# A change to a kernel

A Trainium2 kernel in raw Bass for eight cores. Each change is traced through the code before it is run; then its result is given, and at the end why.

## The inputs

From the reference program:

~~~python
D_MODEL = 1024
BATCH = 8
SEQ = 2048
DEPTH = 1
D_MIX = D_MODEL
CONV_DIM = D_MIX // 2
CONV_KSIZE = 3
SB_HEADS = 8
SB_HEAD_DIM = 64
SB_DIM = SB_HEADS * SB_HEAD_DIM
Q_BLOCK = 128
D_FF = 4 * D_MODEL
N_MOD = 6
EPS = 1e-6
IN_SPLITS = (CONV_DIM, 2 * CONV_DIM, 3 * CONV_DIM,
             3 * CONV_DIM + SB_DIM, 3 * CONV_DIM + 2 * SB_DIM)
D_IN = 3 * CONV_DIM + 3 * SB_DIM
def setup_inputs(seed: int = 0) -> dict:
    key = jax.random.key(seed)
    ks = jax.random.split(key, 20)
    f32 = jnp.float32
    nrm = lambda k, shape, s: jax.random.normal(k, shape, f32) * s
    return {
        "x": nrm(ks[0], (BATCH, SEQ, D_MODEL), 1.0),
        "c": nrm(ks[1], (BATCH, D_MODEL), 1.0),
        "w_ada": nrm(ks[2], (D_MODEL, N_MOD * D_MODEL), D_MODEL ** -0.5),
        "b_ada": nrm(ks[3], (N_MOD * D_MODEL,), 0.01),
        "norm1_g": 1.0 + nrm(ks[4], (D_MODEL,), 0.02),
        "w_in": nrm(ks[5], (D_MODEL, D_IN), D_MODEL ** -0.5),
        "conv_w": nrm(ks[6], (CONV_KSIZE, CONV_DIM), CONV_KSIZE ** -0.5),
        "q_norm_g": 1.0 + nrm(ks[7], (SB_HEAD_DIM,), 0.02),
        "k_norm_g": 1.0 + nrm(ks[8], (SB_HEAD_DIM,), 0.02),
        "conv_out_g": 1.0 + nrm(ks[9], (CONV_DIM,), 0.02),
        "attn_out_g": 1.0 + nrm(ks[10], (SB_DIM,), 0.02),
        "w_out": nrm(ks[11], (D_MIX, D_MODEL), D_MIX ** -0.5),
        "norm2_g": 1.0 + nrm(ks[12], (D_MODEL,), 0.02),
        "w_ff1": nrm(ks[13], (D_MODEL, D_FF), D_MODEL ** -0.5),
        "w_ff2": nrm(ks[14], (D_FF, D_MODEL), D_FF ** -0.5),
    }
~~~

## The kernel

This version passes the check below. Parts that the changes do not touch are left out, as marked.

~~~python
import numpy as np
import ml_dtypes
import concourse.bass as bass
import concourse.mybir as mybir
from contextlib import ExitStack
from concourse.bass_utils import run_bass_kernel_spmd
F32 = mybir.dt.float32
BF16 = mybir.dt.bfloat16
AF = mybir.ActivationFunctionType
ALU = mybir.AluOpType
S = 2048
D = 1024
DIN = 3072
DFF = 4096
EPS = 1e-6
KB = 1024
NV = 96
V_C, V_BADA, V_G1, V_G2, V_CONV, V_GQ, V_GK, V_GMIX = 0, 8, 56, 64, 72, 84, 85, 86
C_ID, C_TRI, C_COMP, C_BLK, C_ONES, C_NEGM = 0, 128, 256, 384, 512, 640
SM_MODT = 0
SM_A1, SM_S1, SM_A2, SM_S2 = 48, 56, 64, 72
SM_SC32 = 80
SM_SS1, SM_RS1, SM_SS2, SM_RS2 = 88, 104, 120, 136
SM_SSM, SM_RSM = 152, 184
SM_HALO = 216
SM_C64, SM_EPS = 224, 225
NTT = 4
UNITS = []
# ... lines 29 to 32 left out
NU = len(UNITS)
COMPS = [sum(1 for u in UNITS[:n] if u[2] > 0) for n in range(NU + 1)]
LASTU = [n for n, u in enumerate(UNITS) if u[2] == 0]
def qlo_of(n):
    i, c, kb = UNITS[n]
    return max(0, kb - 4 * i) * 128
FSTEPS = [(0, 0), (1, 0), (2, 0), (3, 0)] + [(q, t) for q in (3, 0, 1, 2) for t in (1, 2, 3)]
HALVES = ("Q", "V", "C", "F1", "F2")
ADA_HEAD = (2, 0, 3, 1)
ADA_MID = (6, 7, 8, 9, 4, 5, 11, 10)
GATE = (4, 5, 10, 11)
TURN1 = ()
TURN2 = (1, 2, 3)
def on_act(task):
    k = task[0]
    if k == "T":
        return task[1] == 0 and (task[2] > 3 or task[2] % 2 == 0)
    if k == "N":
        return task[1] > 0 and task[2] % 2 == 0
    if k == "F1":
        return task[1] >= 4
    return False
def apart(task):
    return task[0] == "Q" and task[1] == 0 and task[2] < 7
def group(task):
    return task[:-1] if task[0] in HALVES else task
def filler():
    conv = lambda t: [("C", t, j, p, h) for j in range(4) for p in range(3) for h in range(2)]
    norm = lambda t: [("T", t, kc) for kc in range(8)] if t not in TURN1 else []
    qk = lambda t, m: [("Q", t, m, 0), ("Q", t, m, 1), ("Q", t, 4 + m, 0), ("Q", t, 4 + m, 1)]
    val = lambda t, m: [("V", t, m, 0), ("V", t, m, 1)]
    out = lambda t: [("O", t, tbi, fh, p) for tbi in range(4) for fh in range(2) for p in range(2)]
    norm2 = lambda t: [("N", t, kc) for kc in range(8)] if t not in TURN2 else []
    f1 = lambda s: [("F1", s, ffc, h) for ffc in range(8) for h in range(2)]
    f2 = lambda s: [("F2", s, tbi, fh, h) for tbi in range(4) for fh in range(2) for h in range(2)]
    def weave(a, b, n):
        return [x for i in range(max(len(a), len(b)) // n + 1) for x in a[i * n:i * n + n] + b[i * n:i * n + n]]
    q = norm(0) + [("A", ci) for ci in ADA_HEAD]
    q += [("Q", 0, m, h) for h in range(2) for m in range(7)] + [("Q", 0, 7, h) for h in range(2)]
    for m in (3, 2, 1, 0):
        q += val(0, m)
    q += norm(1)
    qkv = lambda t: [x for m in range(4) for x in qk(t, m) + val(t, m)]
    q += weave(qkv(1), conv(0)[:12], 6) + conv(0)[12:] + [("A", 6)] + norm(2) + [("A", 7)]
    q += weave(qkv(2), conv(1)[:12], 6) + conv(1)[12:] + [("A", 8), ("A", 9)] + norm(3)
    q3 = weave(qkv(3), conv(2)[:6], 6)
    q += q3[:20] + [("A", 4)] + q3[20:] + [("A", 5)] + conv(2)[6:] + [("A", 11)] + conv(3)[:CUT] + out(0) + conv(3)[CUT:] + [("A", 10)] + norm2(0)
    for s in range(4):
        q += f1(s) + f2(s)
    q += out(1) + out(2) + norm2(1) + out(3) + f1(4) + norm2(2) + f2(4) + f1(5) + norm2(3)
    q += f2(5) + f1(6)
    for s in range(7, 16):
        q += f1(s) + f2(s - 1)
    q += f2(15)
    return q
MM = 0.2155
DMA_RATE = 0.34
DMA_LATER = 0.25
TAIL = {"PA": 0.163 + 0.152, "PD": 0.163 + 0.106, "PP": 0.0, "AP": 0.1 + 0.144, "AD": 0.1 + 0.102, "AA": 0.1 + 0.2, "DP": 0.085 + 0.146, "DA": 0.085 + 0.146, "DD": 0.085 + 0.105,
        "PM": 0.3, "AM": 0.3, "DM": 0.2, "MP": 0.0, "MA": 0.0, "MD": 0.0, "MM": 0.0}
SWITCH = {("f", "v"): 0.094, ("v", "s"): 0.121, ("s", "f"): 0.104, ("v", "f"): 0.104, ("f", "s"): 0.1, ("s", "v"): 0.1}
def modes(t):
    if t[0] != "PB":
        return "ff"
    n = t[1]
    first = "v" if avs_of(n) else "s"
    if n >= NU:
        return first + "v"
    return first + ("f" if UNITS[n][2] >= 4 * UNITS[n][0] and not MASK else "s")
def took(e, t):
# ... lines 103 to 130 left out
        return 0.26
    if k == "VY":
        return 0.6
    if k == "VS":
        return 0.345
    if k == "C":
        return (0.6, 0.68, 1.2)[t[3]]
    if k == "CT":
        return (0.39, 0.73, 0.66)[t[3]]
    if k == "F1":
        return 0.61 if on_act(t) else 1.41
    if k == "A":
        return 0.61 if t[1] in GATE else (0.4 if t[1] < 2 else 0.09)
    return {"X": 1.14, "XN": 0.665, "T": 0.455, "TM": 0.25, "QB": 0.665, "V": 0.6, "SC": 0.08, "SA": 0.08, "AF": 0.3, "W": 1.2, "O": 0.67, "NS": 1.15, "NN": 0.67,
            "N": 0.455, "F2": 1.41}[k]
PAIR = True
NA = 3
MASK = False
FIRST8 = ("V", 0, 0, 1)
LATE1 = None
LATE2 = 0
QFIRST = 2
ALIAS = False
def avs_of(n):
    if not PAIR:
        return [n - 3] if 3 <= n < NU + 3 else []
    return [u for u in (n - 4, n - 3) if 0 <= u < NU] if n % 2 == 0 else []
def pb_of(u):
    return next(n for n in range(u + 3, u + 5) if u in avs_of(n))
PB_END = max(pb_of(u) for u in range(NU)) + 1
def held_for(t):
    k = t[0]
    if k == "C" and t[3] == 2:
        return 0.7
    if k in ("F1", "F2"):
        return 0.7
    return None
def evictor(g):
    k = g[0]
    if k == "Q":
        return "D", ("QB",) + g[1:]
    if k == "QB" or on_act(g):
        return "A", g
    return "D", g
HOLD = 0.0
AGE_A, AGE_D, AGE_S = 0, 0.5, 16
LOOK = 25
CUT = 24
def plan():
    q = filler()
    U = lambda i, c, kb: UNITS.index((i, c, kb))
    ops, first = {}, {}
    def op(e, t, *pre):
        ops[(e, t)] = [x for x in pre if x is not None]
    Q = ("Q", "V", "C")
# ... lines 186 to 191 left out
    tile_ops = lambda t, kinds: [("P", x) for x in q if x[0] in kinds and x[1] == t and x[-1] == 1]
    for x in q:
# ... lines 194 to 253 left out
                    op("D", ("NS", t, tbi), ("D", x), *tile_ops(2, Q), ("P", ("C", 3, 3, 0, 1)))
# ... lines 255 to 261 left out
        if k == "F1":
# ... lines 263 to 266 left out
            else:
# ... lines 268 to 270 left out
                ops[("P", x)] += [("A" if on_act(("N", t, kc)) else "D", ("N", t, kc)) for kc in range(4, 8)]
                if on_act(g):
                    op("A", g, ("P", x), ("D", f1[n - 2]), ("M", ("out", 0)), ("A", f1[n - 1]) if on_act(f1[n - 1]) else None)
                op("D", g, ("A", g) if on_act(g) else ("P", x), ("P", ("F2", s - 2, 3, 1, 1)) if s >= 2 else None, ("D", f1[n - 1]) if n else None)
        if k == "F2":
            s, tbi, fh, h = x[1:]
            if h == 0:
                op("P", x, ("M", ("w2", s if s < 4 else -1, FSTEPS[s][0])), *[("D", ("F1", s, f)) for f in range(8)])
            else:
                op("D", x[:-1], ("P", x), ("D", ("A", 10)), ("D", ("A", 11)))
    for t in TURN1:
        for kc in range(8):
            op("D", ("TM", t, kc), *[("M", ("turn1", t, b)) for b in range(4)])
    for t in TURN2:
        for kc in range(8):
            op("A" if on_act(("N", t, kc)) else "D", ("N", t, kc), *[("M", ("turn2", t, b)) for b in range(4)])
    for t in range(4):
        for b in range(4):
            op("D" if t else "A", ("X", t, b), ("M", ("x", t, b)), (("M", ("turn1", t - 1, b)) if t - 1 in TURN1 else ("P", ("T", t - 1, 7))) if t else None)
            op("D", ("XN", t, b), ("A", ("XR", t, b // 2)))
        for p in range(2):
            op("A", ("XR", t, p), ("D" if t else "A", ("X", t, 2 * p)), ("D" if t else "A", ("X", t, 2 * p + 1)))
        op("A", ("RS", t), ("D", ("SC", t, 3)), ("D", ("SA", t, 3)))
        for p in range(2):
            op("A", ("NR", t, p), *[("A" if t else "D", ("NS", t, b)) for b in (2 * p, 2 * p + 1)])
        for b in range(4):
            op("D", ("NN", t, b), ("A", ("NR", t, b // 2)), (("M", ("turn2", t - 1, b)) if t - 1 in TURN2 else ("P", ("N", t - 1, 7))) if t else None, ("M", ("out", 0)) if t else None)
    op("D", ("AF",), *[("D", ("A", c)) for c in (6, 7, 8, 9)])
    for kc in range(8):
        op("D", ("W", kc), ("M", ("wo", kc)), ("D", ("A", 4)), ("D", ("A", 5)), *tile_ops(3, ("Q",)))
    for n, (i, c, kb) in enumerate(UNITS):
        op("P", ("PA", n), ("A", ("AL", n)), ("A", ("AR", n - 1)) if n else None, ("P", ("PA", n - 1)) if n else None)
        op("P", ("PB", n), ("A", ("AU", n - 1)) if n else None, ("D", ("QB", i, c)), ("D", ("QB", i, 4 + c)), ("P", ("PB", n - 1)) if n else None)
        op("A", ("AU", n), ("P", ("PB", n)), ("D", ("VA", n - 4)) if n >= 4 else None)
        if MASK and kb >= 4 * i:
            op("D", ("VM", n), ("A", ("AU", n)))
        op("A", ("AL", n), ("A", ("AU", n)) if not MASK or kb < 4 * i else ("D", ("VM", n)), ("P", ("PA", n - 2)) if n >= 3 else None)
        op("A", ("AR", n), ("P", ("PA", n)), ("D", ("VA", n - 2)) if n >= 2 else None)
        op("D", ("VA", n), ("A", ("AR", n)), ("P", ("PB", pb_of(n - NA))) if n >= NA else None)
        if kb == 0:
# ... lines 311 to 326 left out
    def move(queue, name, mb, *pre):
        op("M", name, *pre)
        dma[queue].append((name, mb))
# ... lines 330 to 338 left out
            move("S", ("turn1", t, b), 0.0, ("D", ("XN", t, b)), *tile_ops(t - 2, Q))
# ... lines 340 to 343 left out
        move("S", ("wo", kc), 0.5, ("D", ("W", kc - 4)) if kc >= 4 else None, *(tile_ops(3, ("V",)) if kc < 4 else []))
    move("S", ("g2b",), 0.5, ("D", ("QB", 3, 7)))
    move("S", ("x1", 0), 2.0, ("D", ("W", 7)), *tile_ops(2, Q))
# ... lines 347 to 382 left out
    after, left = {}, {}
# ... lines 384 to 396 left out
    user, bank, free = {}, {}, {}
    group_open = [None]
    mode = ["f"]
    seq = [0]
    def done(o, at):
        fin[o] = at
        for s in after.get(o, []):
            left[s] -= 1
            if left[s] == 0:
                admit(s)
    def admit(o):
        ready[o] = max([fin[p] + TAIL[p[0] + o[0]] for p in ops[o]] + [0.0])
        if o[0] in open_:
            open_[o[0]].append(o)
# ... lines 411 to 417 left out
    def banks():
        if ("P", FIRST8) not in fin:
            return range(8)
        out = [5, 6, 7]
        if ("A", ("AU", NU - 1)) in fin:
            out = [0, 1] + out
        if ("A", ("AR", NU - 1)) in fin:
            out = [2, 3] + out
        if ("D", ("VY", 15)) in fin:
            out = [4] + out
        return sorted(out)
    INF = 1e9
# ... lines 430 to 482 left out
        def key(o):
            x = o[1]
            if x[0] in att:
                return (ready[o] - (AGE_A if e == "A" else AGE_D), att[x[0]], x[1])
            if x[0] in ("Q", "QB", "QE"):
                return (ready[o] - QFIRST, 4, 0)
            if x[0] in slow and e == "D" and (x[0] != "XN" or x[1] != 1):
                return (ready[o] + AGE_S, 9, 0)
            return (ready[o], 5, 0)
# ... lines 492 to 567 left out
ORDER, BANK, FREE = plan()
def count():
    fill, aev, vev = {}, {}, {}
    nf = na = nv = 0
    for x in ORDER["P"]:
        if x[0] in ("PA", "PB") or x[0] in HALVES and x[-1] == 0:
            continue
        nf += 1
        fill[group(x)] = nf
    for x in ORDER["A"]:
        if x[0] in ("AU", "AL", "AR"):
            continue
        na += 2 if x[0] in ("XR", "RS", "NR") else 1
        aev[x] = na
    for x in ORDER["D"]:
        k = x[0]
        if k in ("VA", "VY", "VS"):
            continue
        if k == "C":
            nv += (1, 2, 2)[x[3]]
        elif k == "CT":
            nv += (1, 2, 1)[x[3]]
        elif k == "F1":
            nv += 1 if on_act(x) else 2
        else:
            nv += 2 if k in ("AF", "F2") else 1
        vev[x] = nv
    return fill, aev, vev
FILL, AEV, VEV = count()
ARENA = 207872
A_AT = [94, 96, 199]
EARLY = {group(x) for x in ORDER["P"][:ORDER["P"].index(("PB", 0))] if x[0] != "PA" and BANK[group(x)] < 5}
assert all(BANK[group(x)] > 4 for x in ORDER["P"][ORDER["P"].index(("PB", 0)):ORDER["P"].index(("PB", NU - 1))] if x[0] not in ("PA", "PB"))
def build(nc):
    di = lambda n, s, d: nc.dram_tensor(n, s, d, kind="ExternalInput").ap()
    x_d = di("x", [S, D], F32)
    vecs_d = di("vecs", [128, NV], F32)
    cbf_d = di("cbf", [128, 768], BF16)
    bada_d = di("b_ada", [6 * D], F32)
    wada_d = di("w_ada", [12 * 128, 4096], F32)
    win_d = di("w_in", [6 * 128, 4096], F32)
    wout_d = di("w_out", [D, D], F32)
    wff1_d = di("w_ff1", [8 * 128, 4096], F32)
    wff2_d = di("w_ff2", [8 * 128, 4096], F32)
    out_d = nc.dram_tensor("out", [S, D], F32, kind="ExternalOutput").ap()
    es = ExitStack()
    sb = lambda n, s, d: es.enter_context(nc.sbuf_tensor(n, s, d))
    sem = lambda n: es.enter_context(nc.semaphore(n))
    AR = sb("arena", [128, ARENA // 2], BF16)
# ... lines 617 to 621 left out
    PS = [es.enter_context(nc.psum_tensor("ps%d" % i, [128, 1024], F32)) for i in range(4)]
    def bank(b):
        return PS[b // 2][:, (b % 2) * 512:(b % 2) * 512 + 512]
    def bank_bf(b):
        return PS[b // 2][:, (b % 2) * 512:(b % 2) * 512 + 256].bitcast(BF16)
    def pair(k):
        return PS[k][:].rearrange("p (a b) -> p a b", b=512)
    def view(kb, shape, dt):
        off = int(kb * KB)
        n = 1
        for d_ in shape[1:]:
            n *= d_
        a = AR[:, off // 2:(off + n * (4 if dt == F32 else 2)) // 2]
        if dt == F32:
            a = a.bitcast(F32)
        if len(shape) == 3:
            a = a.rearrange("p (a b) -> p a b", b=shape[2])
        return a
    sm = lambda o, n=1: small[:, o:o + n]
    ident = cbf[:, C_ID:C_ID + 128]
    TRI = cbf[:, C_TRI:C_TRI + 128]
    COMP = cbf[:, C_COMP:C_COMP + 128]
    BLK = cbf[:, C_BLK:C_BLK + 128]
    ONES = cbf[:, C_ONES:C_ONES + 128]
    NEGM = cbf[:, C_NEGM:C_NEGM + 128]
# ... lines 647 to 655 left out
    WIN_AT = {3: 106, 4: 114, 5: 122, 1: 130, 2: 138, 0: 146}
    win = [view(WIN_AT[f], [128, 8, 512], BF16) for f in range(6)]
    hT = [view(154 + 8 * i, [128, 8, 512], BF16) for i in range(2)]
    xn = view(170, [128, 4, D], BF16)
# ... lines 660 to 668 left out
    XS_AT = [[40, 44, 48, 52], [56, 60, 64, 68], [48, 52, 64, 68], [48, 52, 64, 68]]
    xs = [[view(o, [128, D], F32) for o in row] for row in XS_AT]
# ... lines 671 to 673 left out
    gate2_b = view(194, [128, D], F32)
    RING_AT = [122, 186, 130, 138, 40, 48, 56, 64]
    ring = [view(o, [128, 4, 1024], BF16) for o in RING_AT]
    X1_AT = [[170, 174, 154, 158], [0, 4, 8, 12], [16, 20, 24, 28], [72, 76, 80, 84]]
    x1 = [[view(o, [128, D], F32) for o in row] for row in X1_AT]
# ... lines 679 to 682 left out
    gT = [view(o, [128, 8, 512], BF16) for o in (178, 146)]
    tmpf = view(201, [128, 512], F32)
    r32 = [view(o, [128, 512], F32) for o in (154, 156)]
    ZP, BP, OB = pair(0), pair(1), 4
    ld_cbf, ld_vecs, ld_g1b, ld_g2b, st_out, st_out0 = [sem(n) for n in ("ld_cbf", "ld_vecs", "ld_g1b", "ld_g2b", "st_out", "st_out0")]
    ld_wah = [sem("ld_wah%d" % i) for i in range(4)]
    ld_wa = sem("ld_wa")
    ld_xs = [[sem("ld_xs%d_%d" % (t, b)) for b in range(4)] for t in range(4)]
# ... lines 691 to 698 left out
    p_fill, a_ev, v_ev = [sem(n) for n in ("p_fill", "a_ev", "v_ev")]
# ... lines 700 to 705 left out
    HEAD_V = max(VEV[evictor(g)[1]] for g in EARLY if evictor(g)[0] == "D")
    HEAD_A = max(AEV[evictor(g)[1]] for g in EARLY if evictor(g)[0] == "A")
    spot = {x: n for n, x in enumerate(ORDER["D"])}
    assert max(spot[g] for g in QBS) == spot[QBS[-1]] == spot[("QB", 3, 7)]
    assert [x for x in ORDER["A"] if x[0] == "QB"] == QBS and [x for x in ORDER["D"] if x[0] == "QB"] == QBS
    assert [x for x in ORDER["A"] if x[0] == "Q"] == [("Q",) + g[1:] for g in QBS]
    def ring_of(s):
        if s < 4:
            return 0, s + 1
        return {3: (0, 4), 0: (4, 1), 1: (0, 5), 2: (4, 2)}[FSTEPS[s][0]]
    @block.sync
    def _(sp):
        for b in range(2):
            sp.dma_start(out=xs[0][b], in_=x_d[b * 128:(b + 1) * 128, :]).then_inc(ld_xs[0][b], 16)
        sp.dma_start(out=vecs[:], in_=vecs_d).then_inc(ld_vecs, 16)
        for b in range(2, 4):
            sp.dma_start(out=xs[0][b], in_=x_d[b * 128:(b + 1) * 128, :]).then_inc(ld_xs[0][b], 16)
        sp.dma_start(out=cbf[:], in_=cbf_d).then_inc(ld_cbf, 16)
        for t in (2, 3):
            for b in range(4):
                tb = 4 * t + b
                sp.wait_ge(v_ev, VEV[("XN", 2, b)] if t == 3 else max(VEV[("XN", t1, b1)] for t1 in range(2) for b1 in range(4)))
                sp.dma_start(out=xs[t][b], in_=x_d[tb * 128:(tb + 1) * 128, :]).then_inc(ld_xs[t][b], 16)
        for t in TURN1:
            sp.wait_ge(p_fill, last_of(("Q", "V", "C"), (t - 2,)))
            for b in range(4):
                sp.wait_ge(v_ev, VEV[("XN", t, b)])
                sp.dma_start(out=hT[t % 2][:, :, b * 128:(b + 1) * 128], in_=xn[:, b, :], transpose=True).then_inc(ld_turn1[t][b], 16)
        if 3 in TURN1:
            for b in range(4):
# ... lines 736 to 738 left out
        sp.dma_start(out=g1b, in_=bada_d[2 * D:3 * D].partition_broadcast(128)).then_inc(ld_g1b, 16)
        sp.dma_start(out=wo32[0], in_=wout_d[0:128, :]).then_inc(ld_wo[0], 16)
        sp.wait_ge(v_ev, max(VEV[("XN", 3, b)] for b in range(4)))
        sp.dma_start(out=wo32[1], in_=wout_d[128:256, :]).then_inc(ld_wo[1], 16)
# ... lines 743 to 748 left out
        sp.wait_ge(v_ev, VEV[("QB", 3, 7)])
        sp.dma_start(out=gate2_b, in_=bada_d[5 * D:6 * D].partition_broadcast(128)).then_inc(ld_g2b, 16)
        sp.wait_ge(v_ev, VEV[("W", 7)])
        sp.wait_ge(p_fill, last_of(("Q", "V", "C"), (2,)))
        for b in range(4):
            sp.dma_start(out=x1[0][b], in_=x_d[b * 128:(b + 1) * 128, :]).then_inc(ld_x1[0], 16)
        for t in range(1, 4):
            if t == 1:
# ... lines 757 to 759 left out
                sp.wait_ge(ld_ring[1], 16 * 4)
            if t == 3:
                sp.wait_ge(v_a, NU)
            sp.dma_start(out=x1_all[t], in_=x_d[t * 512:(t + 1) * 512, :].rearrange("(b p) n -> p b n", p=128)).then_inc(ld_x1[t], 16)
        for tbi in range(4):
            sp.wait_ge(v_ev, VEV[("F2", 3, tbi, 1)])
            sp.dma_start(out=out_d[tbi * 128:(tbi + 1) * 128, :], in_=x1[0][tbi]).then_inc(st_out0, 16)
        for t in TURN2:
            sp.wait_ge(p_o, NU)
            for b in range(4):
                sp.wait_ge(v_ev, VEV[("NN", t, b)])
                sp.dma_start(out=h2T[t][:, :, b * 128:(b + 1) * 128], in_=xn2[t][:, b, :], transpose=True).then_inc(ld_turn2[t][b], 16)
        for t in range(1, 4):
            for tbi in range(4):
                if (t, tbi) == (3, 3):
                    break
                sp.wait_ge(v_ev, VEV[("F2", 12 + t, tbi, 1)])
                sp.dma_start(out=out_d[t * 512 + tbi * 128:t * 512 + (tbi + 1) * 128, :], in_=x1[t][tbi]).then_inc(st_out, 16)
        for fh in range(2):
            sp.wait_ge(v_ev, VEV[("F2", 15, 3, fh)])
            sp.dma_start(out=out_d[S - 128:S, fh * 512:fh * 512 + 512], in_=x1[3][3][:, fh * 512:fh * 512 + 512]).then_inc(st_out, 16)
        sp.wait_ge(st_out0, 16 * 4)
        sp.wait_ge(st_out, 16 * 13)
    @block.gpsimd
    def _(pool):
        flat = lambda v: v.rearrange("p a b -> p (a b)")
        def ada_src(ci):
            return wada_d[ci * 128:(ci + 1) * 128, :]
        def win_load(f):
            pool.dma_start(out=flat(win[f]), in_=win_d[f * 128:(f + 1) * 128, :]).then_inc(ld_win[f], 16)
        def win_half(f, h, landed):
            pool.dma_start(out=flat(win[f])[:, 2048 * h:2048 * h + 2048], in_=win_d[f * 128:(f + 1) * 128, 2048 * h:2048 * h + 2048]).then_inc(landed, 16)
        def w1_load(q, h, slot):
            pool.dma_start(out=flat(ring[slot]), in_=wff1_d[(2 * q + h) * 128:(2 * q + h + 1) * 128, :]).then_inc(ld_ring[slot], 16)
        def w2_load(q, h, slot):
            pool.dma_start(out=flat(ring[slot]), in_=wff2_d[(2 * q + h) * 128:(2 * q + h + 1) * 128, :]).then_inc(ld_ring[slot], 16)
        for ci in ADA_HEAD:
            if ci == ADA_HEAD[0]:
                pool.wait_ge(ld_xs[0][1], 16)
            pool.dma_start(out=flat(wa_head[ci]), in_=ada_src(ci)).then_inc(ld_wah[ci], 16)
            if ci == ADA_HEAD[1]:
# ... lines 801 to 805 left out
        for b in range(4):
            pool.dma_start(out=xs[1][b], in_=x_d[(4 + b) * 128:(5 + b) * 128, :]).then_inc(ld_xs[1][b], 16)
        for f in (1, 2, 0):
            win_load(f)
# ... lines 810 to 823 left out
        for q in range(1, 4):
            pool.wait_ge(p_fill, FILL[("F1", q - 1, 7)])
            w1_load(q, 0, 0)
            w1_load(q, 1, 1)
            pool.wait_ge(p_fill, FILL[("F2", q - 1, 3, 1)])
            w2_load(q, 0, 2)
            w2_load(q, 1, 3)
# ... lines 831 to 838 left out
        for q, s, base in ((1, 6, 0), (2, 9, 4)):
            pool.wait_ge(p_fill, FILL[("F1", s, 7)])
            w1_load(q, 0, base)
            w1_load(q, 1, base + 1)
            pool.wait_ge(p_fill, FILL[("F2", s, 3, 1)])
            w2_load(q, 0, base + 2)
            w2_load(q, 1, base + 3)
    @block.tensor
    def _(pe):
        def bank_free(g):
            p = FREE[g]
            if p is None:
                return
            if p[0] == "ATT":
                if p[1] < 2:
                    pe.wait_ge(a_u, NU)
                elif p[1] < 4:
                    pe.wait_ge(a_r, NU)
                else:
                    pe.wait_ge(v_ya, 16)
            elif p[0] == "QB" or p[0] in ("T", "N", "F1") and on_act(p):
                pe.wait_ge(a_ev, AEV[p])
            elif p[0] == "Q":
                pe.wait_ge(v_ev, VEV[("QB",) + p[1:]])
            else:
                after = {"F2": 1, "F1": 1}.get(p[0], 0)
                if p[0] == "C":
                    after = (0, 0, 1)[p[3]]
                pe.wait_ge(v_ev, VEV[p] - after)
        def h_ready(t, hs=(0, 1)):
            if t:
                pe.wait_ge(v_ev, max(VEV[("TM" if t in TURN1 else "T", t, kc)] for h in hs for kc in range(4 * h, 4 * h + 4)))
            else:
                if 0 in hs:
                    pe.wait_ge(v_ev, max(VEV[("T", 0, kc)] for kc in (1, 3)))
                    pe.wait_ge(a_ev, max(AEV[("T", 0, kc)] for kc in (0, 2)))
                if 1 in hs:
                    pe.wait_ge(v_ev, max(VEV[("TM", 0, kc)] for kc in range(4, 8)))
        def fill(task):
# ... lines 878 to 908 left out
            if k == "QB":
                t, it = task[1:]
                bank_free(task)
                pe.wait_ge(a_ev, AEV[("Q", t, it)])
                pe.matmul(bank(BANK[task]), lhsT=BLK, rhs=sq[QBS.index(task) % 2], start=True, stop=True).then_inc(p_fill, 1)
            if k == "V":
# ... lines 915 to 988 left out
            if k == "F1":
# ... lines 990 to 993 left out
                if h == 0:
                    bank_free(g)
                pe.wait_ge(v_ev, max(VEV[("N", t, kc)] for kc in range(4 * h, 4 * h + 4) if not on_act(("N", t, kc))))
                if t:
                    pe.wait_ge(a_ev, max(AEV[("N", t, kc)] for kc in range(4 * h, 4 * h + 4, 2)))
                pe.wait_ge(ld_ring[base + h], 16 * loads)
                for kc in range(4 * h, 4 * h + 4):
                    last = pe.matmul(bank(BANK[g]), lhsT=ring[base + h][:, kc % 4, ffc * 128:(ffc + 1) * 128], rhs=h2T[t][:, kc, :], start=kc == 0, stop=kc == 7)
                if h == 1:
                    last.then_inc(p_fill, 1)
            if k == "F2":
                s, tbi, fh, h = task[1:]
                g = task[:-1]
                base, loads = ring_of(s)
                if h == 0:
                    bank_free(g)
                    pe.wait_ge(v_ev, max(VEV[("F1", s, f)] for f in range(8)))
                pe.wait_ge(ld_ring[base + 2 + h], 16 * loads)
                for ffc in range(4 * h, 4 * h + 4):
                    last = pe.matmul(bank(BANK[g]), lhsT=gT[s % 2][:, ffc, tbi * 128:(tbi + 1) * 128], rhs=ring[base + 2 + h][:, ffc % 4, fh * 512:(fh + 1) * 512], start=ffc == 0, stop=ffc == 7)
                if h == 1:
                    last.then_inc(p_fill, 1)
        def remainders(n):
            qlo = qlo_of(n)
            start = UNITS[n][2] == 4 * UNITS[n][0] + 3
            if n and UNITS[n - 1][2] > 0:
                qp = qlo_of(n - 1)
                pe.wait_ge(a_r, n)
                for h in range(2):
                    last = pe.matmul(BP[:, h, qp:512], lhsT=COMP, rhs=sp_v[(n - 1) % 3][:, h, qp:512], start=False, stop=False, skip_group_check=True)
                last.then_inc(p_comp, 1)
            elif n:
                pe.wait_ge(a_r, n)
            pe.wait_ge(a_sp, n + 1)
            for h in range(2):
                last = pe.matmul(BP[:, h, qlo:512], lhsT=TRI, rhs=sp_v[n % 3][:, h, qlo:512], start=start, stop=False, skip_group_check=True)
            last.then_inc(p_b, 1)
# ... lines 1031 to 1044 left out
        def scores(n):
# ... lines 1046 to 1059 left out
                for h in range(2):
                    last = pe.matmul(ZP[:, h, qlo:qlo + 128], lhsT=ident, rhs=NEGM, start=False, stop=True, skip_group_check=True)
            last.then_inc(p_z, 1)
        for x in ORDER["P"]:
            if x[0] == "PA":
                remainders(x[1])
            elif x[0] == "PB":
                for u in avs_of(x[1]):
                    weighted(u)
                if x[1] < NU:
                    scores(x[1])
            else:
                fill(x)
    @block.scalar
    def _(act):
        def part(task):
            k = task[0]
            if k == "X":
                b = task[2]
                act.wait_ge(ld_xs[0][b], 16)
                act.activation(out=xn[:, b, :], in_=xs[0][b], func=AF.Square, accum_out=sm(SM_SS1 + b), scale=float(D) ** -0.5).then_inc(a_ev, 1)
            if k == "XR":
                t, p = task[1:]
                e, col = AEV[task], 4 * t + 2 * p
                if t == 0:
                    act.wait_ge(a_ev, max(AEV[("X", t, b)] for b in range(2 * p, 2 * p + 2)))
                else:
                    act.wait_ge(v_ev, max(VEV[("X", t, b)] for b in range(2 * p, 2 * p + 2)))
                act.activation(out=sm(SM_SS1 + col, 2), in_=sm(SM_SS1 + col, 2), func=AF.Ln, bias=sm(SM_EPS)).then_inc(a_ev, 1)
                act.wait_ge(a_ev, e - 1)
                act.activation(out=sm(SM_RS1 + col, 2), in_=sm(SM_SS1 + col, 2), func=AF.Exp, scale=-0.5).then_inc(a_ev, 1)
            if k == "T":
                t, kc = task[1:]
                act.wait_ge(p_fill, FILL[task])
                if kc > 3:
                    act.activation(out=hT[0][:, kc, :], in_=bank_bf(BANK[task]), func=AF.Identity).then_inc(a_ev, 1)
                else:
                    act.wait_ge(v_mod1, 2)
                    act.activation(out=hT[0][:, kc, :], in_=bank_bf(BANK[task]), func=AF.Identity, scale=sm(SM_A1 + kc), bias=sm(SM_S1 + kc)).then_inc(a_ev, 1)
            if k == "Q":
                t, it = task[1:3]
                n = QBS.index(("QB", t, it))
                if n >= 2:
                    act.wait_ge(p_fill, FILL[QBS[n - 2]])
                act.wait_ge(p_fill, FILL[task])
                act.activation(out=sq[n % 2], in_=bank(BANK[task]), func=AF.Square).then_inc(a_ev, 1)
            if k == "QB":
                n = QBS.index(task)
                if n >= 2:
                    act.wait_ge(v_ev, VEV[QBS[n - 2]])
                act.wait_ge(p_fill, FILL[task])
                act.activation(out=rin[n % 2], in_=bank(BANK[task]), func=AF.Ln, bias=sm(SM_C64)).then_inc(a_ev, 1)
            if k == "QE":
                n = QBS.index(("QB",) + task[1:])
                act.wait_ge(a_ev, AEV[QBS[n]])
                act.activation(out=rin[n % 2], in_=rin[n % 2], func=AF.Exp, scale=-0.5).then_inc(a_ev, 1)
            if k == "RS":
                t = task[1]
                e = AEV[task]
                act.wait_ge(v_ev, VEV[("SC", t, 3)])
                act.wait_ge(v_ev, VEV[("SA", t, 3)])
                act.activation(out=sm(SM_SSM + 8 * t, 8), in_=sm(SM_SSM + 8 * t, 8), func=AF.Ln, scale=1.0 / 512, bias=sm(SM_EPS)).then_inc(a_ev, 1)
                act.wait_ge(a_ev, e - 1)
                act.activation(out=sm(SM_RSM + 8 * t, 8), in_=sm(SM_SSM + 8 * t, 8), func=AF.Exp, scale=-0.5).then_inc(a_ev, 1)
            if k == "NS":
                t, tbi = task[1:]
                act.wait_ge(v_ev, VEV[("O", t, tbi, 1, 1)])
                act.wait_ge(p_fill, FILL[("F1", 3, 7)])
                if t > 1:
                    act.wait_ge(a_ev, AEV[("NS", t - 1, tbi)])
                act.activation(out=junk2[:, tbi, :], in_=x1[t][tbi], func=AF.Square, accum_out=sm(SM_SS2 + 4 * t + tbi), scale=float(D) ** -0.5).then_inc(a_ev, 1)
            if k == "NR":
                t, p = task[1:]
                e, col = AEV[task], 4 * t + 2 * p
                if t:
                    act.wait_ge(a_ev, max(AEV[("NS", t, b)] for b in (2 * p, 2 * p + 1)))
                else:
                    act.wait_ge(v_ev, max(VEV[("NS", t, b)] for b in (2 * p, 2 * p + 1)))
                act.activation(out=sm(SM_SS2 + col, 2), in_=sm(SM_SS2 + col, 2), func=AF.Ln, bias=sm(SM_EPS)).then_inc(a_ev, 1)
                act.wait_ge(a_ev, e - 1)
                act.activation(out=sm(SM_RS2 + col, 2), in_=sm(SM_SS2 + col, 2), func=AF.Exp, scale=-0.5).then_inc(a_ev, 1)
            if k == "N":
                t, kc = task[1:]
# ... lines 1143 to 1146 left out
                else:
                    act.wait_ge(p_fill, FILL[task])
                    if t == 3:
                        act.wait_ge(v_a, NU)
                act.activation(out=h2T[t][:, kc, :], in_=h2T[t][:, kc, :] if t in TURN2 else bank_bf(BANK[task]), func=AF.Identity, scale=sm(SM_A2 + kc), bias=sm(SM_S2 + kc)).then_inc(a_ev, 1)
            if k == "F1":
                n = F1S.index(task)
                act.wait_ge(st_out0, 16 * 4)
                act.wait_ge(v_ev, VEV[F1S[n - 2]])
                act.wait_ge(p_fill, FILL[task])
                act.activation(out=r32[n % 2], in_=bank(BANK[task]), func=AF.Relu).then_inc(a_ev, 1)
        act.wait_ge(ld_vecs, 16)
        act.activation(out=sm(SM_SC32, 8), in_=vecs[:, V_C:V_C + 8], func=AF.Silu).then_inc(a_sc, 1)
        act.wait_ge(v_const, 4)
        for x in ORDER["A"]:
            if x[0] == "AU":
# ... lines 1163 to 1166 left out
                act.wait_ge(p_z, n + 1)
                act.activation(out=u_v[n % 4][:, :, qlo:512], in_=ZP[:, :, qlo:512], func=AF.Exp, scale=8.0).then_inc(a_u, 1)
            elif x[0] == "AL":
                n = x[1]
# ... lines 1171 to 1174 left out
                act.wait_ge(a_u, n + 1)
                act.activation(out=sp_v[n % 3][:, :, qlo:512], in_=u_v[n % 4][:, :, qlo:512], func=AF.Ln, bias=1.0).then_inc(a_sp, 1)
            elif x[0] == "AR":
                n = x[1]
# ... lines 1179 to 1181 left out
                act.wait_ge(p_b, n + 1)
                act.activation(out=r_v[n % 2][:, :, qlo:512], in_=BP[:, :, qlo:512], func=AF.Exp, scale=-1.0).then_inc(a_r, 1)
            else:
                part(x)
    @block.vector
    def _(dve):
        cw = lambda j, k: vecs[:, V_CONV + 3 * j + k:V_CONV + 3 * j + k + 1]
        def part(task):
            k = task[0]
            if k == "X":
# ... lines 1192 to 1194 left out
                else:
                    dve.wait_ge(p_fill, FILL[("T", t - 1, 7)])
                dve.wait_ge(ld_xs[t][b], 16)
                dve.scalar_tensor_tensor(out=xn[:, b, :], in0=xs[t][b], scalar=1.0 / D, in1=xs[t][b], op0=ALU.mult, op1=ALU.mult, accum_out=sm(SM_SS1 + 4 * t + b)).then_inc(v_ev, 1)
            if k == "XN":
                t, b = task[1:]
                dve.wait_ge(a_ev, AEV[("XR", t, b // 2)])
                dve.tensor_scalar_mul(out=xn[:, b, :], in0=xs[t][b], scalar1=sm(SM_RS1 + 4 * t + b)).then_inc(v_ev, 1)
            if k == "T":
                t, kc = task[1:]
                if t >= 2:
                    dve.wait_ge(p_fill, last_of(("Q", "V", "C"), (t - 2,)))
                dve.wait_ge(p_fill, FILL[task])
                dve.tensor_scalar(out=hT[t % 2][:, kc, :], in0=bank_bf(BANK[task]), scalar1=sm(SM_A1 + kc), scalar2=sm(SM_S1 + kc), op0=ALU.mult, op1=ALU.add).then_inc(v_ev, 1)
            if k == "TM":
                t, kc = task[1:]
# ... lines 1211 to 1213 left out
                else:
                    dve.wait_ge(a_ev, AEV[("T", 0, kc)])
                dve.tensor_scalar(out=hT[t % 2][:, kc, :], in0=hT[t % 2][:, kc, :], scalar1=sm(SM_A1 + kc), scalar2=sm(SM_S1 + kc), op0=ALU.mult, op1=ALU.add).then_inc(v_ev, 1)
            if k == "QB":
                t, it = task[1:]
                f, c = it // 4, it % 4
                dst = q_v[t % 2][:, c, :] if f == 0 else k_v[:, c, t * 512:(t + 1) * 512]
                if f == 0 and t >= 2:
                    dve.wait_ge(p_z, sum(1 for u in UNITS if u[0] <= t - 2))
                dve.wait_ge(a_ev, AEV[("QE", t, it)])
                dve.scalar_tensor_tensor(out=dst, in0=bank(BANK[("Q", t, it)]), scalar=vecs[:, V_GQ + f:V_GQ + f + 1], in1=rin[QBS.index(task) % 2], op0=ALU.mult, op1=ALU.mult).then_inc(v_ev, 1)
            if k == "V":
                t, tbi = task[1:3]
                dve.wait_ge(p_fill, FILL[task])
                dve.tensor_copy(v_v[:, 4 * t + tbi, :], bank(BANK[task])).then_inc(v_ev, 1)
            if k == "C":
# ... lines 1230 to 1237 left out
                if p == 1:
# ... lines 1239 to 1245 left out
                    dve.wait_ge(p_fill, FILL[task])
                    dve.tensor_tensor(out=cu[:, 2:514], in0=b, in1=csb, op=ALU.mult).then_inc(v_ev, 1)
                if p == 2:
                    ydst = yc[t][:, j, :]
# ... lines 1250 to 1252 left out
                    dve.wait_ge(p_fill, FILL[task])
                    dve.tensor_tensor(out=ydst, in0=b, in1=acc, op=ALU.mult).then_inc(v_ev, 1)
                    dve.wait_ge(v_ev, e - 1)
                    if n:
                        dve.wait_ge(p_fill, FILL[SCS[n - 1]])
                    dve.tensor_tensor(out=ysq, in0=ydst, in1=ydst, op=ALU.mult).then_inc(v_ev, 1)
            if k == "CT":
                t, j, n = task[1:]
# ... lines 1261 to 1265 left out
                if n == 1:
                    dve.tensor_copy(sm(SM_HALO + 2 * j, 2), cu[:, 512:514]).then_inc(v_ev, 1)
                    dve.scalar_tensor_tensor(out=acc, in0=cu[:, 1:513], scalar=cw(j, 1), in1=acc, op0=ALU.mult, op1=ALU.add).then_inc(v_ev, 1)
                if n == 2:
                    dve.scalar_tensor_tensor(out=acc, in0=cu[:, 0:512], scalar=cw(j, 0), in1=acc, op0=ALU.mult, op1=ALU.add).then_inc(v_ev, 1)
            if k in ("SC", "SA"):
                t, j = task[1:]
# ... lines 1273 to 1276 left out
                else:
                    dve.wait_ge(v_ev, VEV[(k, t, j - 1)])
                    dve.tensor_tensor(out=col, in0=bank(BANK[task])[:, 0:4], in1=col, op=ALU.add).then_inc(v_ev, 1)
            if k == "A":
                ci = task[1]
# ... lines 1282 to 1284 left out
                if ci in GATE:
# ... lines 1286 to 1289 left out
                    dst = (g1b if ci < 6 else gate2_b)[:, half * 512:(half + 1) * 512]
                    dve.tensor_tensor(out=dst, in0=b, in1=dst, op=ALU.add).then_inc(v_ev, 1)
                else:
                    dve.tensor_tensor(out=sm(SM_MODT + 4 * ci, 4), in0=b[:, 0:4], in1=vecs[:, V_BADA + 4 * ci:V_BADA + 4 * ci + 4], op=ALU.add).then_inc(v_ev, 1)
                if ci < 2:
                    o = 4 * ci
                    dve.wait_ge(v_ev, max(VEV[("A", ci)], VEV[("A", ci + 2)]))
                    dve.scalar_tensor_tensor(out=sm(SM_A1 + o, 4), in0=sm(SM_MODT + 8 + o, 4), scalar=1.0, in1=vecs[:, V_G1 + o:V_G1 + o + 4], op0=ALU.add, op1=ALU.mult).then_inc(v_mod1, 1)
                    dve.tensor_copy(sm(SM_S1 + o, 4), sm(SM_MODT + o, 4)).then_inc(v_mod1, 1)
                    dve.wait_ge(v_mod1, 2 * ci + 2)
            if k == "AF":
                dve.wait_ge(v_ev, max(VEV[("A", ci)] for ci in range(6, 10)))
                dve.scalar_tensor_tensor(out=sm(SM_A2, 8), in0=sm(SM_MODT + 32, 8), scalar=1.0, in1=vecs[:, V_G2:V_G2 + 8], op0=ALU.add, op1=ALU.mult).then_inc(v_ev, 1)
                dve.tensor_copy(sm(SM_S2, 8), sm(SM_MODT + 24, 8)).then_inc(v_ev, 1)
            if k == "W":
# ... lines 1305 to 1307 left out
                dve.wait_ge(p_fill, last_of(("Q",), (3,)))
                dve.scalar_tensor_tensor(out=wog[:, kc, :], in0=wo32[kc % 4], scalar=vecs[:, V_GMIX + kc:V_GMIX + kc + 1], in1=g1b, op0=ALU.mult, op1=ALU.mult).then_inc(v_ev, 1)
            if k == "O":
                t, tbi, fh, p = task[1:]
                dst = x1[t][tbi][:, fh * 512:(fh + 1) * 512]
                dve.wait_ge(ld_x1[t], 16 if t else 64)
                dve.wait_ge(a_ev, AEV[("RS", t)])
                if p:
                    dve.wait_ge(v_ev, VEV[("O", t, tbi, fh, 0)])
                dve.wait_ge(p_fill, FILL[task])
                dve.scalar_tensor_tensor(out=dst, in0=bank(BANK[task]), scalar=sm(SM_RSM + 8 * t + 4 * p + tbi), in1=dst, op0=ALU.mult, op1=ALU.add).then_inc(v_ev, 1)
            if k == "NS":
                t, tbi = task[1:]
                dve.wait_ge(v_ev, max(VEV[("O", t, tbi, 1, 1)], VEV[("O", t, tbi, 0, 1)]))
                dve.wait_ge(p_fill, FILL[("C", 3, 3, 0)])
                dve.scalar_tensor_tensor(out=xn2[t][:, tbi, :], in0=x1[t][tbi], scalar=1.0 / D, in1=x1[t][tbi], op0=ALU.mult, op1=ALU.mult, accum_out=sm(SM_SS2 + 4 * t + tbi)).then_inc(v_ev, 1)
            if k == "NN":
                t, tbi = task[1:]
                dve.wait_ge(a_ev, AEV[("NR", t, tbi // 2)])
                if t:
                    if t - 1 in TURN2:
# ... lines 1329 to 1331 left out
                    dve.wait_ge(st_out0, 16 * 4)
                dve.tensor_scalar_mul(out=xn2[t][:, tbi, :], in0=x1[t][tbi], scalar1=sm(SM_RS2 + 4 * t + tbi)).then_inc(v_ev, 1)
            if k == "N":
                t, kc = task[1:]
# ... lines 1336 to 1341 left out
                if t == 0:
                    dve.wait_ge(p_fill, last_of(("Q", "V", "C"), (3,)))
                dve.tensor_scalar(out=h2T[t][:, kc, :], in0=h2T[t][:, kc, :] if t in TURN2 else bank_bf(BANK[task]), scalar1=sm(SM_A2 + kc), scalar2=sm(SM_S2 + kc), op0=ALU.mult, op1=ALU.add).then_inc(v_ev, 1)
            if k == "F1":
                s, ffc = task[1:3]
                e, n = VEV[task], F1S.index(task)
                if s >= 2:
                    dve.wait_ge(p_fill, FILL[("F2", s - 2, 3, 1)])
                if s == 0:
                    dve.wait_ge(p_fill, max(FILL[("A", 10)], FILL[("A", 11)]))
                if on_act(task):
                    dve.wait_ge(a_ev, AEV[task])
                    r = r32[n % 2]
                else:
                    dve.wait_ge(p_fill, FILL[task])
                    r = tmpf
                    dve.wait_ge(v_ev, e - 2)
                    dve.tensor_scalar_max(out=r, in0=bank(BANK[task]), scalar1=0.0).then_inc(v_ev, 1)
                    dve.wait_ge(v_ev, e - 1)
                dve.tensor_tensor(out=gT[s % 2][:, ffc, :], in0=r, in1=r, op=ALU.mult).then_inc(v_ev, 1)
            if k == "F2":
                s, tbi, fh = task[1:4]
                e, t = VEV[task], FSTEPS[s][1]
                dst = x1[t][tbi][:, fh * 512:(fh + 1) * 512]
                dve.wait_ge(p_fill, FILL[task])
                dve.wait_ge(v_ev, e - 2)
                dve.tensor_tensor(out=tmpf, in0=bank(BANK[task]), in1=gate2_b[:, fh * 512:(fh + 1) * 512], op=ALU.mult).then_inc(v_ev, 1)
                dve.wait_ge(v_ev, e - 1)
                dve.tensor_tensor(out=dst, in0=dst, in1=tmpf, op=ALU.add).then_inc(v_ev, 1)
        dve.memset(sm(SM_EPS), EPS).then_inc(v_const, 1)
        dve.memset(sm(SM_C64), 64.0 * EPS).then_inc(v_const, 1)
        dve.memset(sm(SM_SS1, 16), 0.0).then_inc(v_const, 1)
        dve.memset(sm(SM_SS2, 16), 0.0).then_inc(v_const, 1)
        dve.wait_ge(a_sc, 1)
        dve.wait_ge(ld_cbf, 16)
        dve.tensor_copy(scbf[:], sm(SM_SC32, 8)).then_inc(v_scb, 1)
        for kc in range(8):
            dve.tensor_scalar_mul(out=scb[:, kc, :], in0=ONES, scalar1=sm(SM_SC32 + kc)).then_inc(v_scb, 1)
        for x in ORDER["D"]:
            if x[0] == "VA":
                n = x[1]
                qlo = qlo_of(n)
                if n >= NA:
                    dve.wait_ge(p_o, n - NA + 1)
                dve.wait_ge(a_r, n + 1)
                dve.tensor_tensor(out=a_v[n % NA][:, :, qlo:512], in0=u_v[n % 4][:, :, qlo:512], in1=r_v[n % 2][:, :, qlo:512], op=ALU.mult).then_inc(v_a, 1)
            elif x[0] == "VY":
                m = x[1]
# ... lines 1390 to 1397 left out
                dve.wait_ge(p_o, LASTU[m] + 1)
                dve.tensor_copy(dst, bank(OB)).then_inc(v_ya, 1)
            elif x[0] == "VS":
                m = x[1]
# ... lines 1402 to 1404 left out
                dve.wait_ge(v_ya, m + 1)
                dve.tensor_tensor(out=yasq, in0=dst, in1=dst, op=ALU.mult).then_inc(v_yasq, 1)
            else:
                part(x)
    es.close()
def prep_inputs(inputs):
# ... lines 1411 to 1435 left out
    for b in range(x.shape[0]):
# ... lines 1437 to 1442 left out
        vecs[:, V_GQ] = np.tile(f(inputs["q_norm_g"]), 2)
        vecs[:, V_GK] = np.tile(f(inputs["k_norm_g"]), 2)
# ... lines 1445 to 1450 left out
_CACHE = {}
def kernel(**inputs):
    in_maps = prep_inputs(inputs)
    if "nc" not in _CACHE:
        nc = bass.Bass("TRN2", target_bir_lowering=False)
        build(nc)
        _CACHE["nc"] = nc
    nc = _CACHE["nc"]
    res = run_bass_kernel_spmd(nc, in_maps, core_ids=list(range(8)))
    out = np.stack([np.asarray(r["out"], dtype=np.float32) for r in res.results], axis=0)
    return out
~~~

## The check

Each version is built for the chip and then run in the instruction-level simulator with its race detector on. The run must end, and the outputs must be finite and agree with the reference within bounds. A version can fail by a data race, a semaphore race, a deadlock, NaN or inf, wrong values, a read of memory that it has not written, or a refusal by the build. The simulator fills memory that was never written with NaN and refuses most reads of bytes that still belong to an earlier tile.

## Change 1, to the kernel above

~~~diff
--- before.py
+++ after.py
@@ -54,6 +54,8 @@
     return False
 def apart(task):
     return task[0] == "Q" and task[1] == 0 and task[2] < 7
+def x_on_act(t, b):
+    return t == 0 or t == 1 and b in XACT
 def group(task):
     return task[:-1] if task[0] in HALVES else task
 def filler():
@@ -146,6 +148,7 @@
 PAIR = True
 NA = 3
 MASK = False
+XACT = (1, 3)
 FIRST8 = ("V", 0, 0, 1)
 LATE1 = None
 LATE2 = 0
@@ -286,10 +289,10 @@
             op("A" if on_act(("N", t, kc)) else "D", ("N", t, kc), *[("M", ("turn2", t, b)) for b in range(4)])
     for t in range(4):
         for b in range(4):
-            op("D" if t else "A", ("X", t, b), ("M", ("x", t, b)), (("M", ("turn1", t - 1, b)) if t - 1 in TURN1 else ("P", ("T", t - 1, 7))) if t else None)
+            op("A" if x_on_act(t, b) else "D", ("X", t, b), ("M", ("x", t, b)), (("M", ("turn1", t - 1, b)) if t - 1 in TURN1 else ("P", ("T", t - 1, 7))) if t else None)
             op("D", ("XN", t, b), ("A", ("XR", t, b // 2)))
         for p in range(2):
-            op("A", ("XR", t, p), ("D" if t else "A", ("X", t, 2 * p)), ("D" if t else "A", ("X", t, 2 * p + 1)))
+            op("A", ("XR", t, p), *[("A" if x_on_act(t, b) else "D", ("X", t, b)) for b in (2 * p, 2 * p + 1)])
         op("A", ("RS", t), ("D", ("SC", t, 3)), ("D", ("SA", t, 3)))
         for p in range(2):
             op("A", ("NR", t, p), *[("A" if t else "D", ("NS", t, b)) for b in (2 * p, 2 * p + 1)])
@@ -595,6 +598,8 @@
     return fill, aev, vev
 FILL, AEV, VEV = count()
 ARENA = 207872
+LAST = ("F2", 15, 3, 1)
+assert [x for x in ORDER["P"] if x[0] not in ("PA", "PB")][-1][:-1] == LAST == ORDER["D"][-1]
 A_AT = [94, 96, 199]
 EARLY = {group(x) for x in ORDER["P"][:ORDER["P"].index(("PB", 0))] if x[0] != "PA" and BANK[group(x)] < 5}
 assert all(BANK[group(x)] > 4 for x in ORDER["P"][ORDER["P"].index(("PB", 0)):ORDER["P"].index(("PB", NU - 1))] if x[0] not in ("PA", "PB"))
@@ -775,11 +780,11 @@
                     break
                 sp.wait_ge(v_ev, VEV[("F2", 12 + t, tbi, 1)])
                 sp.dma_start(out=out_d[t * 512 + tbi * 128:t * 512 + (tbi + 1) * 128, :], in_=x1[t][tbi]).then_inc(st_out, 16)
-        for fh in range(2):
-            sp.wait_ge(v_ev, VEV[("F2", 15, 3, fh)])
-            sp.dma_start(out=out_d[S - 128:S, fh * 512:fh * 512 + 512], in_=x1[3][3][:, fh * 512:fh * 512 + 512]).then_inc(st_out, 16)
+        for lo, hi, done in ((0, 512, VEV[("F2", 15, 3, 0)]), (512, 768, VEV[LAST]), (768, 1024, VEV[LAST] + 2)):
+            sp.wait_ge(v_ev, done)
+            sp.dma_start(out=out_d[S - 128:S, lo:hi], in_=x1[3][3][:, lo:hi]).then_inc(st_out, 16)
         sp.wait_ge(st_out0, 16 * 4)
-        sp.wait_ge(st_out, 16 * 13)
+        sp.wait_ge(st_out, 16 * 14)
     @block.gpsimd
     def _(pool):
         flat = lambda v: v.rearrange("p a b -> p (a b)")
@@ -1009,6 +1014,13 @@
                     bank_free(g)
                     pe.wait_ge(v_ev, max(VEV[("F1", s, f)] for f in range(8)))
                 pe.wait_ge(ld_ring[base + 2 + h], 16 * loads)
+                if g == LAST:
+                    for n in range(2 if h else 0):
+                        for ffc in range(8):
+                            last = pe.matmul(bank(BANK[g])[:, n * 256:n * 256 + 256], lhsT=gT[s % 2][:, ffc, tbi * 128:(tbi + 1) * 128],
+                                             rhs=ring[base + 2 + ffc // 4][:, ffc % 4, fh * 512 + n * 256:fh * 512 + n * 256 + 256], start=ffc == 0, stop=ffc == 7)
+                        last.then_inc(p_fill, 1)
+                    return
                 for ffc in range(4 * h, 4 * h + 4):
                     last = pe.matmul(bank(BANK[g]), lhsT=gT[s % 2][:, ffc, tbi * 128:(tbi + 1) * 128], rhs=ring[base + 2 + h][:, ffc % 4, fh * 512:(fh + 1) * 512], start=ffc == 0, stop=ffc == 7)
                 if h == 1:
@@ -1075,16 +1087,19 @@
         def part(task):
             k = task[0]
             if k == "X":
-                b = task[2]
-                act.wait_ge(ld_xs[0][b], 16)
-                act.activation(out=xn[:, b, :], in_=xs[0][b], func=AF.Square, accum_out=sm(SM_SS1 + b), scale=float(D) ** -0.5).then_inc(a_ev, 1)
+                t, b = task[1:]
+                if t:
+                    act.wait_ge(p_fill, FILL[("T", t - 1, 7)])
+                act.wait_ge(ld_xs[t][b], 16)
+                act.activation(out=xn[:, b, :], in_=xs[t][b], func=AF.Square, accum_out=sm(SM_SS1 + 4 * t + b), scale=float(D) ** -0.5).then_inc(a_ev, 1)
             if k == "XR":
                 t, p = task[1:]
                 e, col = AEV[task], 4 * t + 2 * p
-                if t == 0:
-                    act.wait_ge(a_ev, max(AEV[("X", t, b)] for b in range(2 * p, 2 * p + 2)))
-                else:
-                    act.wait_ge(v_ev, max(VEV[("X", t, b)] for b in range(2 * p, 2 * p + 2)))
+                for b in range(2 * p, 2 * p + 2):
+                    if x_on_act(t, b):
+                        act.wait_ge(a_ev, AEV[("X", t, b)])
+                    else:
+                        act.wait_ge(v_ev, VEV[("X", t, b)])
                 act.activation(out=sm(SM_SS1 + col, 2), in_=sm(SM_SS1 + col, 2), func=AF.Ln, bias=sm(SM_EPS)).then_inc(a_ev, 1)
                 act.wait_ge(a_ev, e - 1)
                 act.activation(out=sm(SM_RS1 + col, 2), in_=sm(SM_SS1 + col, 2), func=AF.Exp, scale=-0.5).then_inc(a_ev, 1)
@@ -1363,6 +1378,15 @@
                 s, tbi, fh = task[1:4]
                 e, t = VEV[task], FSTEPS[s][1]
                 dst = x1[t][tbi][:, fh * 512:(fh + 1) * 512]
+                if task == LAST:
+                    for n in range(2):
+                        w = slice(n * 256, n * 256 + 256)
+                        dve.wait_ge(p_fill, FILL[task] + n)
+                        dve.wait_ge(v_ev, e - 2 + 2 * n)
+                        dve.tensor_tensor(out=tmpf[:, w], in0=bank(BANK[task])[:, w], in1=gate2_b[:, fh * 512 + n * 256:fh * 512 + n * 256 + 256], op=ALU.mult).then_inc(v_ev, 1)
+                        dve.wait_ge(v_ev, e - 1 + 2 * n)
+                        dve.tensor_tensor(out=dst[:, w], in0=dst[:, w], in1=tmpf[:, w], op=ALU.add).then_inc(v_ev, 1)
+                    return
                 dve.wait_ge(p_fill, FILL[task])
                 dve.wait_ge(v_ev, e - 2)
                 dve.tensor_tensor(out=tmpf, in0=bank(BANK[task]), in1=gate2_b[:, fh * 512:(fh + 1) * 512], op=ALU.mult).then_inc(v_ev, 1)
~~~

### Trace

**1. The diff, in order.**
- `x_on_act`: true for t = 0, and for t = 1 with b in `XACT`. It is read only at call time.
- `XACT = (1, 3)`.
- `plan()`: the engine of ("X", 1, 1) and ("X", 1, 3) becomes A, and the XR predecessors follow.
- `LAST` and an assert on the ends of ORDER["P"] and ORDER["D"].
- sync: the last row tile leaves in three DMAs (columns 0-512, 512-768, 768-1024), and the final `st_out` wait is 16 * 14.
- tensor: the F2 group LAST becomes two groups of 256 columns in one bank, each raising `p_fill`.
- scalar: X for t = 1 touches `xs[1][b]`, `xn[:, b, :]` and one `SM_SS1` column. XR waits per b.
- vector: LAST becomes two multiply/add pairs on 256 columns, over `tmpf`, `gate2_b`, `x1[3][3]` and `v_ev`.

**2. Are the names and counts consistent?** `XACT` is a module constant set before `plan()` is called. `count()` adds 1 to `na` for an X in ORDER["A"], and VEV then has no ("X", 1, 1). The printed readers of X counts are in XR: for t = 1, p = 0 it waits for VEV[("X",1,0)] and AEV[("X",1,1)]; for p = 1, VEV[("X",1,2)] and AEV[("X",1,3)]. For t = 0 both waits use AEV, and for t = 2 and 3 both use VEV. No printed lookup asks for a missing key.

**3. Can ACT overwrite `xn[:, 1, :]` while the transposes of tile 0 read it?** ACT waits for `p_fill >= FILL[("T", 0, 7)]`. PE matmuls complete in program order, so every fill counted up to that value is finished. `norm(0)` lists kc 0 to 7, and the DVE form of X uses the same bound in its printed `else`. The relative T order chosen by the scheduler lies in lines left out. For any T before T(0,7), the wait closes the write after read. The previous writer, DVE XN(0, b), comes before those transposes.

**4. Is the new Square ordered with its later users?** XN(1, 1) writes the same `xn` row after `a_ev >= AEV[("XR", 1, 0)]`, and XR itself waits for X(1,1). ACT writes column SM_SS1+5 and DVE writes SM_SS1+4: 4 bytes each, disjoint. The memset of that area is covered by `act.wait_ge(v_const, 4)`. The value is the sum of (x·D^-0.5)², which equals the DVE sum of x²/D. `xs[1][1]` and `xs[1][3]` sit at 60 and 68 KiB; their loads raise `ld_xs[1][b]` to 16, and ACT waits for it. The reload of 68 KiB as `xs[2][3]` waits for every XN of tiles 0 and 1. Those follow XR, which follows X. The reuse is closed.

**5. Can the moved X make a cycle?** Its new waits are a DMA and T(0,7). The plan has the same two predecessors, ("M", ("x", t, b)) and ("P", ("T", 0, 7)), so the ACT order should place X after work that can finish without it. The picking code is left out (pick, took). XN(1, b) still follows XR in the plan. No printed line has tile 0 depend on X(1, b).

**6. Do the assert and the LAST branch match?** `f2(15)` ends with ("F2", 15, 3, 1, 1); cutting its last field gives LAST. That DVE eviction depends on the last matmul group. Whether the left-out scheduler places it last cannot be read in full, but nothing printed comes after `f2(15)`. At h = 0, `bank_free(g)`, the gT wait and the ring wait run, then `range(0)` runs nothing and the branch returns. At h = 1 the wait for ring base+3 joins the one already made for base+2. All eight ffc then have weights: `base + 2 + ffc // 4`, row `ffc % 4`. Columns are 512-767 and then 768-1023.

**7. Do the semaphore values meet?** Let F = FILL[LAST] and e = VEV[LAST]. PE raises `p_fill` to F, then F+1. DVE with n = 0 waits F and e-2, multiplies (e-1), waits e-1 and adds (e). With n = 1 it waits F+1 and e, multiplies (e+1), waits e+1 and adds (e+2). Sync sends 512-768 at e and 768-1024 at e+2. The first add has completed before the first of these sends; the later add writes other columns. `st_out` totals 11 + 3 = 14 DMAs, or 224 = 16 * 14. Since LAST is final on both engines, the extra increments shift no later count.

**8. Does the second group's `start=True` spoil the first sum?** Both groups lie in one 2 KiB bank. The Trainium skill's PSUM page says that such a matmul clears the has_written bits of the whole bank in the quadrants it writes, but not the data. Group 0 has finished its eight matmuls before group 1 starts, so nothing accumulates there again. Columns 256-511 begin with an overwrite. The sums are right.

**9. May DVE read the first half while PE writes the second?** PE issues:
- n = 0: eight matmuls into `bank(BANK[g])[:, 0:256]`, the last one with `.then_inc(p_fill, 1)`, value F;
- n = 1: eight matmuls into `bank(BANK[g])[:, 256:512]`, with no wait before them.

DVE, on `dve.wait_ge(p_fill, FILL[task] + 0)`, runs `tensor_tensor(out=tmpf[:, w], in0=bank(BANK[task])[:, w], ...)` over columns 0-255 of the same bank, on all 128 partitions. Its other wait, `v_ev >= e - 2`, concerns earlier DVE work only. PE waits for no DVE increment between the two groups. The PE writes of group 1 and this DVE read are therefore unordered, in the same bank and the same four quadrants.

**10. Do the disjoint columns close it?** The Trainium skill's PSUM page says that a TensorE write and a VectorE read in one bank and quadrant collide even at disjoint columns. The hardware does not arbitrate: it raises an error, and the read can return wrong data. By its matmul timing, eight warm matmuls of 256 columns take about 8 × 109 ns, or 0.87 µs. The DVE read of 256 fp32 values can start once F and `e - 2` are reached and lasts a few tenths of a µs, so it may meet that span. Had the DVE been late, the pair would still be unordered.

**11. Does other printed code already rely on such an overlap?** In `remainders` PE waits for `a_r >= n` before writing BP again. `bank_free` waits for the evictor's reading instruction before a bank is reused, and the old LAST raised `p_fill` only after its final matmul into the bank. The printed places keep one engine per bank at a time; the new branch is the exception.

**12. Other operands.** The 256-column slices of `tmpf`, `gate2_b` and `x1[3][3]` are fp32 in SBUF, and DVE takes one PSUM input. All are legal. `tmpf[:, 256:512]` is written after the first pair completes. No space is added.

**13. Weighing.** The X move to ACT and the counting close. The remaining fault is the split of LAST within one bank: group 1 of PE against the DVE read of group 0, with nothing between them, on every schedule. By bytes alone the columns are disjoint, so the run would pass only if the check did not look at PSUM by bank. The forecast is a PSUM bank conflict at the last F2 tile.

Verdict before the run: it fails with a data race (chance of passing: 30 in 100).

### Result

The version failed with a data race.

~~~text
PsumBankConflict: PSUM bank conflict (core 0): DVE READ(ps0) and the earlier PE WRITE(ps0) both use PSUM bank 0, partitions 0-31, and nothing orders them: the earlier instruction is PE instruction #5064 and engine DVE is only synchronized with PE instructions through #5056.
Prior Instruction I-8041 :  PE Matmult out=[dt.float32@ps0_set+256:[[1024, 128], [1, 256]]] in=[dt.bfloat16@arena_set+36608:[[103936, 128], [1, 256]], dt.bfloat16@arena_set+78720:[[103936, 128], [1, 128]]] start_tensor_calc=False stop_tensor_calc=True tile_size=(128, 128) tile_position=(0, 0)  update:S[p_fill]++1
Current Instruction I-13405 : DVE TensorTensor out=[dt.float32@arena_set+51456:[[51968, 128], [1, 256]]] in=[dt.float32@ps0_set:[[1024, 128], [1, 256]], dt.float32@arena_set+50176:[[51968, 128], [1, 256]]] op=AluOpType.mult  update:S[v_ev]++1
~~~

## Trying a fix

Steps 9 and 10 found this. PE #5064 is the eighth matmul of group n = 1 (`ps0_set+256`, stop True); `p_fill` value F vouches only through #5056, the last of n = 0. The DVE multiply reads `ps0_set`, partitions 0-31 included. The second group needs its own free bank.

~~~diff
--- before.py
+++ after.py
@@ -601,4 +601,6 @@
 LAST = ("F2", 15, 3, 1)
 assert [x for x in ORDER["P"] if x[0] not in ("PA", "PB")][-1][:-1] == LAST == ORDER["D"][-1]
+LAST_ON = {BANK[group(x)]: group(x) for x in ORDER["P"] if x[0] not in ("PA", "PB")}
+BESIDE = next(group(x) for x in ORDER["P"] if x[:2] == ("F2", 15) and LAST_ON[BANK[group(x)]] == group(x) != LAST)
 A_AT = [94, 96, 199]
 EARLY = {group(x) for x in ORDER["P"][:ORDER["P"].index(("PB", 0))] if x[0] != "PA" and BANK[group(x)] < 5}
@@ -1017,6 +1019,8 @@
                 if g == LAST:
                     for n in range(2 if h else 0):
+                        if n:
+                            pe.wait_ge(v_ev, VEV[BESIDE] - 1)
                         for ffc in range(8):
-                            last = pe.matmul(bank(BANK[g])[:, n * 256:n * 256 + 256], lhsT=gT[s % 2][:, ffc, tbi * 128:(tbi + 1) * 128],
+                            last = pe.matmul(bank(BANK[(g, BESIDE)[n]])[:, n * 256:n * 256 + 256], lhsT=gT[s % 2][:, ffc, tbi * 128:(tbi + 1) * 128],
                                              rhs=ring[base + 2 + ffc // 4][:, ffc % 4, fh * 512 + n * 256:fh * 512 + n * 256 + 256], start=ffc == 0, stop=ffc == 7)
                         last.then_inc(p_fill, 1)
@@ -1384,5 +1388,5 @@
                         dve.wait_ge(p_fill, FILL[task] + n)
                         dve.wait_ge(v_ev, e - 2 + 2 * n)
-                        dve.tensor_tensor(out=tmpf[:, w], in0=bank(BANK[task])[:, w], in1=gate2_b[:, fh * 512 + n * 256:fh * 512 + n * 256 + 256], op=ALU.mult).then_inc(v_ev, 1)
+                        dve.tensor_tensor(out=tmpf[:, w], in0=bank(BANK[(task, BESIDE)[n]])[:, w], in1=gate2_b[:, fh * 512 + n * 256:fh * 512 + n * 256 + 256], op=ALU.mult).then_inc(v_ev, 1)
                         dve.wait_ge(v_ev, e - 1 + 2 * n)
                         dve.tensor_tensor(out=dst[:, w], in0=dst[:, w], in1=tmpf[:, w], op=ALU.add).then_inc(v_ev, 1)
~~~

`BESIDE` is the last user of another bank. PE waits for `VEV[BESIDE] - 1`, its PSUM read, before writing there, so both halves have a bank apart. That eviction precedes `LAST` in ORDER["D"], so no cycle forms, and the counts stay as they were. The risks are that the left-out bank choice gives no such group, which stops the module, and wrong values, since the failed run never reached the comparison. Both look small. Chance of passing: 92 in 100.

The patched version passed the check.

The run bears out the cause: with group 1 in `BANK[BESIDE]` behind its own wait, the check passes (not run on a chip). The patch cures the fault. It keeps both column groups, the three stores and the X move, and gives up only one more bank and a wait for an eviction that DVE makes before `LAST`. The feared lack of a `BESIDE` group did not occur. The wait was not tested apart from the bank change. A bank of its own was not strictly needed: a PE wait for DVE's first multiply, `v_ev` at e-1, before group 1 would also order the pair in the same bank (not run).

## Why change 1 failed

The deciding rule is on the Trainium skill's PSUM page, and the message reports its breach: two engines on one bank and quadrant must be ordered, whatever the columns. Before the change, one increment after the last matmul of `LAST` kept DVE out until PE had finished with the bank.

A chip would likely be harmed (not run): group 1 follows group 0 on PE with no wait, while the increment of group 0's last matmul lets the first read start, and the page reports `PSUM_COLLISION` and wrong data for such a pair.

The trace in hindsight. The forecast was right. Step 9 decided it, with step 10 ruling out the disjoint-column defence; both hold.

Recounted: 11 + 3 = 14 DMAs, 224 in all; DVE's second add ends at e+2.

Step 5 rested on the left-out picking code and step 3 partly on it. Step 6 left the ORDER assert open; the run reached simulation, so the assert holds. The message names only the bank pair, but the patched version keeps the X move, the three stores and the counts, so under this check those doubts are settled.

To carry over. When one accumulation group in a PSUM bank is split so that another engine can read the first part early, check that the later matmuls either go to another bank (or other quadrants) that is free, or wait for that read; disjoint columns do not order them.
